# mLSTM and latent-attention layers with gated feed-forward blocks, prompt and samples

A Trainium2 kernel in Tile, and a series of changes to it. Each change is traced through the code, then its result is given.

The kernel runs 1024 prompt tokens and 8 sample tokens, 1032 columns in all, through an mLSTM layer, a latent-attention layer and their feed-forward blocks. Weights and activations are split into a float32r high part and a remainder, and `mm3` adds three TensorE products per 128-row slice in PSUM, for three chunks of `CW` = 344 columns. ScalarE makes the high parts and the table functions, VectorE and GpSimd make the remainders and the elementwise work, and DMAs load weights and spill intermediates to DRAM scratch. In `mlstm`, chunk generators are interleaved with the projections in `fill`, so that TensorE has work while a chunk is open. Tiles come from tagged pools with a fixed number of slots, and the dependencies tracked on those tiles order the engines.

## The inputs

The reference program's inputs, by name, type and shape:

~~~text
x_prompt: float32 [1, 1024, 1024]
x_sample: float32 [8, 1, 1024]
state_mlstm_C: float32 [1, 8, 8, 64, 128]
state_mlstm_n: float32 [1, 8, 8, 64]
state_mlstm_m: float32 [1, 8, 8]
cache_latent: float32 [1, 640, 128, 256]
cache_k_rope: float32 [1, 640, 128, 64]
page_table: int32 [8, 64]
norm_mix: float32 [2, 1024]
norm_ffn: float32 [2, 1024]
norm_final: float32 [1024]
mlstm_w_in: float32 [1, 1024, 3088]
mlstm_b_gates: float32 [1, 16]
mlstm_g_head: float32 [1, 1024]
mlstm_w_out: float32 [1, 1024, 1024]
mla_w_in: float32 [1, 1024, 704]
mla_g_q: float32 [1, 384]
mla_g_kv: float32 [1, 256]
mla_w_uq: float32 [1, 384, 1536]
mla_w_uk: float32 [1, 256, 1024]
mla_w_uv: float32 [1, 256, 1024]
mla_w_o: float32 [1, 1024, 1024]
ffn_w_gate_up: float32 [2, 1024, 5632]
ffn_w_down: float32 [2, 2816, 1024]
~~~

## The kernel

This version passes the check below. Parts that the changes do not touch are left out, as marked.

~~~python
from contextlib import ExitStack
import numpy as np
import concourse.bass as bass
import concourse.tile as tile
from concourse import mybir
from concourse._compat import with_exitstack
F32 = mybir.dt.float32
F32R = mybir.dt.float32r
I32 = mybir.dt.int32
AF = mybir.ActivationFunctionType
ALU = mybir.AluOpType
AX = mybir.AxisListType
PSUM = bass.MemoryType.PSUM
DRAM = bass.MemoryType.DRAM
P = 128
D = 1024
KT = D // P
S = 1024
NS = 8
T = S + NS
NCH = 3
CW = T // NCH
EPS = 1e-6
DFF = 2816
NF = DFF // P
L = 128
NCK = S // L
QL = 384
KVL = 256
SCALE = (128 + 64) ** -0.5
PAST = 8192
BIG = 1e30
C_ID, C_MM, C_MA, C_SL, C_W0, C_MC, C_PM, C_L8, C_QS, C_SI, C_SA, C_M1, C_M2 = np.cumsum(
    [0, 128, 128, 128, 128, 8, 2, 1, 1, 4, 128, 128, 32]).tolist()
C_END = C_M2 + 64
QW = T // 4
ORDER = "R0 P0 P1 R2 P2 t0 R4 P3 t2 P4 R6 P5 t4 P6 P7 t6 A0"
LOADS = "0w1W234567"
START = "T0 T1 T2 C0 M00 T3 T4 T5 C1 M10 M01 T6 T7 S C2 M11 M02 M12"
NONE, DBL, LATE = (0, 31, 30), (3, 11, 27), 30
def host_tables():
# ... lines 42 to 55 left out
    c[:8, C_M1:C_M1 + 32] = np.tile((h[:, None] // 2) == np.arange(4)[None, :], (1, 8))
    c[:8, C_M2:C_M2 + 64] = np.tile(h[:, None] == np.arange(8)[None, :], (1, 8))
# ... lines 58 to 63 left out
class Kern:
    def __init__(self, ctx, tc, io):
        self.ctx, self.tc, self.nc = ctx, tc, tc.nc
        self.__dict__.update(io)
        self.n = 0
    def pool(self, name, bufs=1, side=None, space=None):
        kw = {}
        if side:
            kw["side"] = side
        if space is not None:
            kw["space"] = space
        if space is None:
            kw["reuse_waits"] = "tile"
        return self.tc.alloc_tile_pool(name=name, bufs=bufs, **kw)
    def t(self, pool, shape, tag, dt=F32, bufs=None):
        self.n += 1
        return pool.tile(shape, dt, tag=tag, name=f"{tag}{self.n}", **({"bufs": bufs} if bufs else {}))
    def split(self, hi, lo, src, g=None, lo_eng=None):
        nc = self.nc
        e = lo_eng or nc.vector
        if g is None:
            ins = nc.scalar.activation(hi, src, AF.Copy)
            e.tensor_tensor(lo, src, hi.bitcast(F32), op=ALU.subtract)
        else:
            ins = nc.scalar.activation(hi, src, AF.Copy, scale=g)
            e.scalar_tensor_tensor(lo, src, g, hi.bitcast(F32), op0=ALU.mult, op1=ALU.subtract)
        return ins
    def split_g(self, pool, hi, lo, ps, shape):
        nc = self.nc
        x = self.t(pool, shape, "spl", bufs=2)
        nc.scalar.activation(hi, ps, AF.Copy)
        nc.scalar.copy(x, ps)
        nc.gpsimd.tensor_tensor(lo, x, hi.bitcast(F32), op=ALU.subtract)
    def mm3(self, ps, wh, wl, xh, xl, start, stop):
        mm = self.nc.tensor.matmul
        mm(ps, wh, xh, start=start, stop=False)
        mm(ps, wh, xl, start=False, stop=False)
        mm(ps, wl, xh, start=False, stop=stop)
    def load_w(self, src, nk, m):
        nc = self.nc
        raw = self.t(self.wp, [P, KT * P], "wr")[:, : nk * m].rearrange("p (k m) -> p k m", m=m)
        nc.sync.dma_start(raw, src)
        return self.split_w(raw, nk, m)
    def split_w(self, raw, nk, m, lo_eng=None):
        wh = self.t(self.wp, [P, KT * P], "wh", F32R)[:, : nk * m]
        wl = self.t(self.wp, [P, KT * P], "wl", F32R)[:, : nk * m]
        r = raw.rearrange("p k m -> p (k m)")
        self.split(wh, wl, r, lo_eng=lo_eng)
        f = lambda a: a.rearrange("p (k m) -> p k m", m=m)
        return f(wh), f(wl)
    def wsrc(self, w, r0, nk, c0, m):
        return w[r0: r0 + nk * P, c0: c0 + m].rearrange("(k p) m -> p k m", p=P)
    def linear(self, w, x, nk, m, emit, tags=None, chunks=range(NCH)):
        wh, wl = w
        xh, xl = x
        for c in chunks:
            cs = slice(c * CW, (c + 1) * CW)
            ps = self.mmt((tags or self.TAGS)[c])[:m, :CW]
            for k in range(nk):
                self.mm3(ps, wh[:, k, :], wl[:, k, :], xh[:, k, cs], xl[:, k, cs], k == 0, k == nk - 1)
            emit(c, cs, ps)
    def ahead(self, w, x, nk, m):
        r = []
        self.linear(w, x, nk, m, lambda *a: r.append(a))
        return r
    def rsqrt(self, pool, v, shape, tag):
        V = self.nc.vector
        y = self.t(pool, shape, tag + "y")
        u = self.t(pool, shape, tag + "u")
        V.tensor_scalar(y.bitcast(I32), v.bitcast(I32), 1, None, op0=ALU.logical_shift_right)
        V.tensor_scalar(y.bitcast(I32), y.bitcast(I32), -1.0, float(0x5F3759DF), op0=ALU.mult, op1=ALU.add)
        for _ in range(3):
            V.scalar_tensor_tensor(u, y, -0.5, y, op0=ALU.mult, op1=ALU.mult)
            V.tensor_tensor(u, u, v, op=ALU.mult)
            V.scalar_tensor_tensor(y, u, 1.5, y, op0=ALU.add, op1=ALU.mult)
        return y
    def newton(self, y, u, v):
        nc = self.nc
        nc.vector.tensor_tensor(u, y, y, op=ALU.mult)
        nc.vector.tensor_tensor(u, u, v, op=ALU.mult)
        nc.vector.tensor_scalar(u, u, -0.5, 1.5, op0=ALU.mult, op1=ALU.add)
        nc.vector.tensor_tensor(y, y, u, op=ALU.mult)
    def prep(self, xh, xl, x, g, ss, k, cs, lo_eng=None):
        self.split(xh[:, k, cs], xl[:, k, cs], x[:, k, cs], g, lo_eng)
        self.squares(ss[:, cs], x[:, k, cs], k == 0)
    def squares(self, acc, x, first):
        nc = self.nc
        if first:
            nc.scalar.activation(acc, x, AF.Square)
        else:
            sq = self.t(self.nt, [P, CW], "sq")
            nc.scalar.activation(sq, x, AF.Square)
            nc.gpsimd.tensor_tensor(acc, acc, sq, op=ALU.add)
    def rs_of(self, rs, n, out=None):
        nc = self.nc
        V = nc.vector
        ps = self.tp()[:, :QW]
        for j in range(4):
            nc.tensor.matmul(ps[32 * j:32 * j + 32], self.ones[:, 0:32], rs[:, j * QW:(j + 1) * QW], start=True, stop=True)
        v = self.t(self.nt, [P, QW], "rsv")
        V.tensor_scalar(v, ps, 1.0 / n, EPS, op0=ALU.mult, op1=ALU.add)
        y = self.rsqrt(self.nt, v, [P, QW], "rs")
        for j in range(4):
            ps = self.tp()[:, :QW]
            nc.tensor.matmul(ps, self.ct[:, C_QS + j:C_QS + j + 1].to_broadcast([P, P]), y, start=True, stop=True)
            nc.scalar.copy((rs if out is None else out)[:, j * QW:(j + 1) * QW], ps)
    def setup(self):
        nc = self.nc
        self.gp = self.pool("const")
        self.wp = self.pool("weights", bufs=2)
        self.dp = self.pool("scratch", space=DRAM)
        self.zp = self.pool("z", side="right")
# ... lines 176 to 185 left out
        nc.sync.dma_start(gn[:o], self.gains)
        self.psum(sc=4, mm=2, ss=2)
        ps = self.tp()
        nc.tensor.transpose(ps[:, :o], gn[:o], self.ident[:o, :o])
# ... lines 190 to 193 left out
    def psum(self, **tags):
        if getattr(self, "pp", None):
            self.pp.release()
        self.pp = self.pool("ps", space=PSUM) if tags else None
        self.ptags = tags
    TAGS = ("sc", "sc", "mm")
    def mmt(self, tag="mm"):
        return self.t(self.pp, [P, 512], tag, bufs=self.ptags[tag])
    def tp(self):
        return self.mmt("ss")
    def gcol(self, o):
        return self.g[:, o:o + 1]
    def new_z(self, pool):
        return (self.t(pool, [P, KT, T], "zh", F32R), self.t(pool, [P, KT, T], "zl", F32R))
    def load_x(self):
        nc = self.nc
        V = nc.vector
# ... lines 211 to 214 left out
        X = self.t(xp0, [P, KT, T], "x")
# ... lines 216 to 220 left out
        def chunk(c):
            cs = slice(c * CW, (c + 1) * CW)
            for k in range(KT):
                ins = self.split(z[0][:, k, cs], z[1][:, k, cs], X[:, k, cs], self.gcol(self.G_MIX + k))
            with self.tc.issue_after(ins.ins):
                for t in range(3 * c, min(3 * c + 3, 8)):
                    nc.scalar.activation(junk, xn[t], AF.Square, accum_out=ss[:, t:t + 1])
            if c == 0:
                w0.extend(self.split_w(w[j], KT, P, nc.gpsimd) for j in range(2))
        def products(j, c):
            self.linear(w0[j], z, KT, P, lambda c, cs, ps: early.append((j, c, cs, ps)), chunks=(c,))
        def rows(t):
            for hf in range(2):
                ps = self.tp()
                for j in range(4):
                    nc.tensor.transpose(ps[:, j * P:(j + 1) * P], xn[t][:, (hf * 4 + j) * P:(hf * 4 + j + 1) * P], self.ident)
                src = ps.rearrange("p (j t) -> p j t", j=4)
                (nc.scalar.copy if hf and t < 3 else V.tensor_copy)(X[:, hf * 4:hf * 4 + 4, t * P:(t + 1) * P], src)
        def rest():
            ps = self.tp()
            for k in range(KT):
                nc.tensor.transpose(ps[:, k * NS:(k + 1) * NS], xs[:, k * P:(k + 1) * P], self.ident[:NS, :NS])
            V.tensor_copy(X[:, :, S:], ps[:, :KT * NS].rearrange("p (k b) -> p k b", b=NS))
        xn = [self.t(xp0, [P, D], f"xn{t}") for t in range(8)]
        load = lambda t: nc.sync.dma_start(xn[t], self.x_prompt[0, t * P:(t + 1) * P, :])
        w = [self.t(self.wp, [P, KT * P], "wr").rearrange("p (k m) -> p k m", m=P) for _ in range(2)]
        for x in LOADS:
            if x in "wW":
                j = "wW".index(x)
                nc.sync.dma_start(w[j], self.wsrc(self.mlstm_w_in[0], 0, KT, j * P, P))
            else:
                load(int(x))
        nc.sync.dma_start(xs, self.x_sample[:, 0, :])
        w0, early = [], []
        for op in START.split():
            a = [int(i) for i in op[1:]]
            {"T": rows, "S": rest, "C": chunk, "M": products}[op[0]](*a)
        nc.scalar.activation(junk[:NS], xs, AF.Square, accum_out=ss[:NS, 8:9])
        u, y = (self.t(xp0, [P, 9], "rs" + i) for i in "uy")
        V.tensor_scalar(ss, ss, 1.0 / D, EPS, op0=ALU.mult, op1=ALU.add)
        nc.scalar.activation(u, ss, AF.Sqrt)
        V.reciprocal(y, u)
        self.newton(y, u, ss)
        for h in range(3):
            ps = self.tp()
            n = 4 if h < 2 else 1
            w = 512 if h < 2 else NS
            for j in range(n):
                t = h * 4 + j
                m = P if t < 8 else NS
                nc.tensor.matmul(ps[:, j * P:j * P + m], y[:, t:t + 1].to_broadcast([P, P]), self.ident[:, :m], start=True, stop=True)
            nc.scalar.copy(rs[:, h * 512:h * 512 + w], ps[:, :w])
        nc.gpsimd.dma_start(self.x_d, X)
        xp0.release()
        return z, rs, early
    def mlstm(self, xz, rs, early):
        nc = self.nc
        w_in = self.mlstm_w_in[0]
        p1 = self.pool("m1")
        v = self.t(p1, [P, 8, T], "v")
        bcol = self.t(p1, [8, 2], "bcol")
        pq = self.pool("mqk")
        q = self.t(pq, [P, 4, T], "q")
        k = self.t(pq, [P, 4, T], "k")
        pg = self.pool("mg")
        gi = self.t(pg, [8, T], "gi")
        lf = self.t(pg, [8, T], "lf")
        graw = self.t(pg, [P, KT, 40], "graw")
        nc.gpsimd.memset(graw, 0.0)
        nc.sync.dma_start(graw[:, :, 0:8], self.wsrc(w_in, 0, KT, 3072, 8))
        nc.sync.dma_start(graw[:, :, 32:40], self.wsrc(w_in, 0, KT, 3080, 8))
        with nc.allow_non_contiguous_dma(reason="16 values"):
            nc.sync.dma_start(bcol, self.mlstm_b_gates[0].rearrange("(g h) -> h g", g=2))
        def ev_gate(c, cs, ps):
            nc.vector.tensor_tensor(gi[:, cs], ps[0:8], rs[0:8, cs], op=ALU.mult)
            nc.vector.tensor_tensor(lf[:, cs], ps[32:40], rs[32:40, cs], op=ALU.mult)
        proj = lambda c0, ev, tg=None: self.linear(self.load_w(self.wsrc(w_in, 0, KT, c0, P), KT, P), xz, KT, P, ev, tg)
        def ev_q(j):
            def ev(c, cs, ps):
                nc.vector.tensor_tensor(q[:, j, cs], ps, rs[:, cs], op=ALU.mult)
            return ev
        for j, c, cs, ps in early:
            ev_q(j)(c, cs, ps)
        for j in range(2, 4):
            proj(j * P, ev_q(j))
        for j in range(4):
            def ev(c, cs, ps):
                nc.vector.scalar_tensor_tensor(k[:, j, cs], ps, 0.125, rs[:, cs], op0=ALU.mult, op1=ALU.mult)
            proj(512 + j * P, ev)
        self.linear(self.split_w(graw, KT, 40), xz, KT, 40, ev_gate)
        self.gates(p1, pg, gi, lf, bcol)
        def proj_v(j):
            def ev(c, cs, ps):
                nc.vector.tensor_tensor(v[:, j, cs], ps, rs[:, cs], op=ALU.mult)
            proj(1024 + j * P, ev)
        for j in range(4):
            proj_v(j)
        pg.release()
        o_d = self.t(self.dp, [P, 8, T], "o_d")
        pi = self.pool("mi")
        ms = self.pool("ms")
        def proj_o(c):
            def ev(i, cs, ps):
                ot = self.t(pi, [P, CW], "ot", bufs=2)
                nc.vector.tensor_tensor(ot, ps, rs[:, cs], op=ALU.mult)
                nc.scalar.activation(ot, ot, AF.Tanh, scale=0.5)
                nc.gpsimd.tensor_tensor(ot, ot, self.gcol(self.G_HEAD + c).to_broadcast([P, CW]), op=ALU.mult)
                nc.gpsimd.dma_start(o_d[:, c, cs], ot)
            proj(2048 + c * P, ev, ("mm", "mm", "mm"))
        self.C = []
        for hg in range(2):
            C = self.t(pi, [P, 4, 129], f"C{hg}")
            nc.gpsimd.memset(C, 0.0)
            self.C.append(C)
        fill = [(proj_v, j) for j in range(4, 8)] + [(proj_o, j) for j in range(8)]
        last = None
        for i in range(16):
            g = self.mlstm_chunk(pi, i % 8, i // 8, q, k, v)
            next(g)
            if i in (1,2,3,5,6,8,9,11,12,13,14,15):
                f, j = fill.pop(0)
                f(j)
            if last:
                next(last, None)
            last = g
            if i == 7:
                smp = self.mlstm_sample(ms, q, k, v)
            if i >= 7:
                for _ in range(2 if i < 10 else 1):
                    next(smp, None)
        next(last, None)
        for _ in smp:
            pass
        ms.release()
        pi.release()
        pq.release()
        self.rp.release()
        z = self.new_z(self.zp)
        pz = self.pool("mz")
        for c in range(NCH):
            cs = slice(c * CW, (c + 1) * CW)
            for h in range(8):
                og = self.t(pz, [P, CW], "og", bufs=6)
                nc.sync.dma_start(og, o_d[:, h, cs])
                nc.vector.scalar_tensor_tensor(og, og, self.gcol(self.G_HEAD + h), v[:, h, cs], op0=ALU.add, op1=ALU.mult)
                self.split(z[0][:, h, cs], z[1][:, h, cs], og, lo_eng=nc.gpsimd if h % 3 == 2 else None)
        pz.release()
        p1.release()
        return z
    def gates(self, p1, pg, gi, lf, bcol):
        nc = self.nc
        V = nc.vector
        tmp = self.t(pg, [8, T], "gt")
        V.tensor_scalar(gi, gi, bcol[:, 0:1], None, op0=ALU.add)
        V.tensor_scalar(lf, lf, bcol[:, 1:2], None, op0=ALU.add)
        nc.scalar.activation(tmp, lf, AF.Abs)
        nc.scalar.activation(tmp, tmp, AF.Exp, scale=-1.0)
        nc.scalar.activation(tmp, tmp, AF.Ln, bias=1.0)
        V.scalar_tensor_tensor(lf, lf, 0.0, tmp, op0=ALU.min, op1=ALU.subtract)
        self.gs = self.t(p1, [8, 2, NS], "gs")
        V.tensor_copy(self.gs[:, 0], gi[:, S:])
        V.tensor_copy(self.gs[:, 1], lf[:, S:])
        b = self.t(pg, [8, S], "gb")
        G = self.t(pg, [8, S], "gG")
        wi = self.t(pg, [8, S], "gw")
        p3 = self.t(pg, [96, S], "p3")
        nc.gpsimd.memset(p3, 0.0)
        a, ws, em = p3[0:8], p3[32:40], p3[64:72]
        for c in range(NCK):
            s = slice(c * L, (c + 1) * L)
            V.tensor_tensor_scan(b[:, s], lf[:, s], lf[:, s], 0.0, op0=ALU.add, op1=ALU.bypass)
        V.tensor_tensor(a, gi[:, :S], b, op=ALU.subtract)
        for c in range(NCK):
            s = slice(c * L, (c + 1) * L)
            V.tensor_tensor_scan(G[:, s], a[:, s], a[:, s], -BIG, op0=ALU.max, op1=ALU.max)
        ck = lambda x: x.rearrange("h (c l) -> h c l", l=L)
        last = lambda x: ck(x)[:, :, L - 1]
        bL = self.t(pg, [8, NCK], "bL")
        aL = self.t(pg, [8, NCK], "aL")
        mm = self.t(p1, [8, NCK + 1], "gm")
        V.tensor_copy(bL, last(b))
        V.tensor_tensor(aL, last(G), bL, op=ALU.add)
        V.memset(mm[:, 0:1], 0.0)
        V.tensor_tensor_scan(mm[:, 1:], bL, aL, 0.0, op0=ALU.add, op1=ALU.max)
        mp = mm[:, 0:NCK].unsqueeze(2).to_broadcast([8, NCK, L])
        V.tensor_tensor(ck(G), ck(G), mp, op=ALU.max)
        V.tensor_tensor(b, b, G, op=ALU.add)
        nc.scalar.activation(em, b, AF.Exp, scale=-1.0)
        V.tensor_tensor(ck(wi), mp, ck(G), op=ALU.subtract)
        nc.scalar.activation(wi, wi, AF.Exp)
        gl = self.t(pg, [8, NCK], "gl")
        V.tensor_copy(gl, last(G))
        V.tensor_tensor(ck(ws), ck(a), gl.unsqueeze(2).to_broadcast([8, NCK, L]), op=ALU.subtract)
        nc.scalar.activation(ws, ws, AF.Exp)
        self.G_d = self.t(self.dp, [8, S], "G_d")
        self.wi_d = self.t(self.dp, [8, S], "wi_d")
        nc.sync.dma_start(self.G_d, G)
        nc.sync.dma_start(self.wi_d, wi)
        with nc.allow_non_contiguous_dma(reason="8 values"):
            nc.sync.dma_start(self.m_p.rearrange("a b h -> h (a b)"), mm[:, NCK:NCK + 1])
        self.tok = self.t(p1, [P, NCK, 3, 8], "tok")
        for hf in range(2):
            ps = self.tp()
            for j in range(4):
                c = hf * 4 + j
                nc.tensor.transpose(ps[:, j * 96:(j + 1) * 96], p3[:, c * L:(c + 1) * L], self.ident[:96, :96])
            V.tensor_copy(self.tok[:, hf * 4:hf * 4 + 4], ps[:, :384].rearrange("p (j i r) -> p j i r", j=4, i=3)[:, :, :, 0:8])
    def mlstm_chunk(self, pi, c, hg, q, k, v):
        nc = self.nc
        V = nc.vector
# ... lines 431 to 436 left out
        for hh in range(2):
            src = self.wi_d.rearrange("(hp hh) s -> hh hp s", hh=2)[hh, j2, s]
            nc.sync.dma_start(wb[hh * 64:(hh + 1) * 64], src.unsqueeze(0).to_broadcast([64, 2, L]))
        a_t, ws_t, em_t = (self.tok[:, c, r, h4] for r in range(3))
        E = Gb
        for h in range(4):
            V.scalar_tensor_tensor(E[:, h], Gb[:, h], a_t[:, h:h + 1], self.ct[:, C_MM:C_MM + P], op0=ALU.subtract, op1=ALU.max)
        nc.scalar.activation(E, E, AF.Exp, scale=-1.0)
        for hh in range(2):
# ... lines 446 to 462 left out
        C = self.C[hg]
# ... lines 464 to 515 left out
    def mlstm_sample(self, pi, q, k, v):
        nc = self.nc
        V = nc.vector
# ... lines 519 to 585 left out
        def products(b, Ct):
            ps = self.tp()[:, 0:8]
            for j in range(4):
                nc.tensor.matmul(ps[:, 2 * j:2 * j + 2], Ct[:, j], qm[:, b, j], start=True, stop=True)
            V.tensor_copy(hq[:, b], ps)
# ... lines 591 to 618 left out
    def out_proj(self, w, z, gbase, last=False):
# ... lines 620 to 623 left out
        X = self.t(self.xpool, [P, KT, T], "x")
        self.nt = self.pool("nt")
        if last:
            self.fz = self.pool("fz")
        xz = self.new_z(self.fz)
        rs = self.t(self.fz, [P, T], "rs")
        for d in range(KT):
            (nc.gpsimd if last else nc.sync).dma_start(X[:, d], self.x_d[:, d])
        for d in range(KT):
            def ev(c, cs, ps):
                nc.vector.tensor_tensor(X[:, d, cs], X[:, d, cs], ps, op=ALU.add)
                self.prep(xz[0], xz[1], X, self.gcol(gbase + d), rs, d, cs)
            self.linear(self.w0 if last and d == 0 else self.load_w(self.wsrc(w, 0, KT, d * P, P), KT, P), z, KT, P, ev)
        wg = self.ffn_w_gate_up[1 if last else 0]
        self.lead = self.ahead(self.load_w(self.wsrc(wg, 0, KT, 0, P), KT, P), xz, KT, P)
        self.rs_of(rs, D)
        self.zp.release()
        if last:
            self.p2.release()
        return X, xz, rs
    def ffn(self, layer, X, z, rs, done):
        nc = self.nc
        V = nc.vector
# ... lines 647 to 649 left out
        groups = (5, 5, 4, 4, 4)
        for gi, ng in enumerate(groups):
            ah, al = [], []
            for f in range(f0, f0 + ng):
# ... lines 654 to 658 left out
                def ev_g(c, cs, ps):
                    g1 = self.t(fp, [P, CW], "g1", bufs=2)
                    V.tensor_tensor(g1, ps, rs[:, cs], op=ALU.mult)
                    nc.scalar.activation(g1, g1, AF.Silu)
                    sg[c] = self.t(fp, [P, CW], "sg", bufs=4)
                    nc.gpsimd.tensor_tensor(sg[c], g1, rs[:, cs], op=ALU.mult)
                def ev_u(c, cs, ps):
                    V.tensor_tensor(sg[c], ps, sg[c], op=ALU.mult)
                    self.split(h[:, cs], l[:, cs], sg[c], lo_eng=nc.gpsimd)
                if f == 0:
                    for a in self.lead:
                        ev_g(*a)
                else:
                    self.linear(self.load_w(self.wsrc(wg, 0, KT, f * P, P), KT, P), z, KT, P, ev_g)
                self.linear(self.load_w(self.wsrc(wg, 0, KT, DFF + f * P, P), KT, P), z, KT, P, ev_u)
            last = gi == len(groups) - 1
            if last and layer == 1:
                self.fz.release()
                self.finish(wd, f0, ng, ah, al, X)
                break
            for d in range(KT):
                wh, wl = self.load_w(self.wsrc(wd, f0 * P, ng, d * P, P), ng, P)
                for c in range(NCH):
                    cs = slice(c * CW, (c + 1) * CW)
                    ps = self.mmt(self.TAGS[c])[:, :CW]
                    for j in range(ng):
                        self.mm3(ps, wh[:, j], wl[:, j], ah[j][:, cs], al[j][:, cs], j == 0, j == ng - 1)
                    V.tensor_tensor(X[:, d, cs], X[:, d, cs], ps, op=ALU.add)
                    if last:
                        done(d, cs)
            f0 += ng
        fp.release()
    def mla(self, z, rs):
        nc = self.nc
        V = nc.vector
        w_in = self.mla_w_in[0]
        p2 = self.p2 = self.pool("m2", side="right")
        kk = self.t(p2, [P, S], "kk", F32R)
        kl = self.t(p2, [P, S], "kl", F32R)
        self.ckS = self.t(p2, [P, 2, NS], "ckS")
        self.krS = self.t(p2, [64, NS], "krS")
        self.idx = self.t(p2, [P, 64], "idx", I32)
        self.pc = self.pool("m3", side="right")
        ckh = self.t(self.pc, [P, 2, S], "ckh", F32R)
        ckl = self.t(self.pc, [P, 2, S], "ckl", F32R)
        cqp = self.pool("cq", side="right")
        cqh = self.t(cqp, [P, 3, T], "cqh", F32R)
        cql = self.t(cqp, [P, 3, T], "cql", F32R)
        rc = self.t(cqp, [P, T], "rc")
        rn = self.t(cqp, [P, T], "rn")
        rq = self.t(cqp, [P, T], "rq")
        wT = self.t(cqp, [P, 8, 2, P], "wT")
        mt = self.nt = self.pool("mt", side="right")
        kf = self.t(mt, [P, 2, T], "kf")
        rf = self.t(mt, [64, T], "rf")
        rtab = self.t(mt, [P, T], "rtab")
        nc.sync.dma_start(rc, self.rope_t[:, 0])
        nc.sync.dma_start(rn, self.rope_t[:, 1])
        s2 = self.t(mt, [P, T], "s2")
        def ev_k(j):
            def ev(c, cs, ps):
                V.tensor_tensor(kf[:, j, cs], ps, rs[:, cs], op=ALU.mult)
                self.squares(s2[:, cs], kf[:, j, cs], j == 0)
            return ev
        def ev_q(j):
            def ev(c, cs, ps):
                f = self.t(mt, [P, CW], "cf", bufs=3)
                V.tensor_tensor(f, ps, rs[:, cs], op=ALU.mult)
                self.squares(rq[:, cs], f, j == 0)
                self.split(cqh[:, j, cs], cql[:, j, cs], f, self.gcol(self.G_Q + j))
            return ev
        def ev_r(c, cs, ps):
            tr = self.t(mt, [P, CW], "tr")
            V.tensor_tensor(tr, ps, rs[:, cs], op=ALU.mult)
            V.tensor_tensor(rf[:, cs], tr[0:64], rc[0:64, cs], op=ALU.mult)
            V.tensor_tensor(tr[0:64], tr[64:P], rn[64:P, cs], op=ALU.mult)
            V.tensor_tensor(rf[:, cs], rf[:, cs], tr[0:64], op=ALU.add)
            w = slice(c * CW, min((c + 1) * CW, S))
            for o in (0, 64):
                nc.scalar.activation(kk[o:o + 64, w], rf[:, w], AF.Copy)
                V.tensor_tensor(kl[o:o + 64, w], rf[:, w], kk[0:64, w].bitcast(F32), op=ALU.subtract)
        lw = lambda c0, m: self.load_w(self.wsrc(w_in, 0, KT, c0, m), KT, m)
        for a in self.lead:
            ev_k(0)(*a)
        self.linear(lw(QL + P, P), z, KT, P, ev_k(1))
        self.page_index(mt)
        wr = self.t(self.wp, [P, KT * P], "wr").rearrange("p (k m) -> p k m", m=P)
        src = self.wsrc(w_in, 0, KT, QL + KVL, 64)
        for d, o, w in ((0, 0, 64), (64, 32, 32), (96, 0, 32)):
            nc.sync.dma_start(wr[:, :, d:d + w], src[:, :, o:o + w])
        self.linear(self.split_w(wr, KT, P), z, KT, P, ev_r)
        self.rs_of(s2, KVL)
        for c in range(NCH):
            cs = slice(c * CW, (c + 1) * CW)
            w = slice(c * CW, min((c + 1) * CW, S))
            for j in range(2):
                V.scalar_tensor_tensor(kf[:, j, cs], kf[:, j, cs], self.gcol(self.G_KV + j), s2[:, cs], op0=ALU.mult, op1=ALU.mult)
                self.split(ckh[:, j, w], ckl[:, j, w], kf[:, j, w], lo_eng=nc.gpsimd)
        for j in range(3):
            self.linear(lw(j * P, P), z, KT, P, ev_q(j))
        V.tensor_copy(self.krS, rf[:, S:])
        V.tensor_copy(self.ckS, kf[:, :, S:])
        wuk = []
        for f in range(2):
            w = self.t(self.wp, [P, KT * P], "wr")
            nc.sync.dma_start(w, self.mla_w_uk[0][f * P:(f + 1) * P, :])
            wuk.append(w)
        for h in range(0, 8, 2):
            ps = self.tp().rearrange("p (i f c) -> p i f c", i=2, f=2)
            for i in range(2):
                for f in range(2):
                    nc.tensor.transpose(ps[:, i, f], wuk[f][:, (h + i) * P:(h + i + 1) * P], self.ident)
            nc.scalar.copy(wT[:, h:h + 2], ps)
        for t in range(4):
            ps = self.tp().rearrange("p (i c) -> p i c", i=2)
            for i in range(2):
                for j in range(2):
                    nc.tensor.transpose(ps[:, i, j * P:(j + 1) * P], kf[:, j, (2 * t + i) * P:(2 * t + i + 1) * P], self.ident)
            lo = self.t(mt, [P, 2, 256], "lo", bufs=2)
            nc.scalar.copy(lo, ps)
            nc.gpsimd.dma_start(self.lat_p[0, 0, 2 * t * P:(2 * t + 2) * P].rearrange("(i p) c -> p i c", p=P), lo)
        ps = self.tp().rearrange("p (i c) -> p i c", i=8)
        for t in range(8):
            nc.tensor.transpose(ps[:, t], rf[:, t * P:(t + 1) * P], self.ident[0:64, 0:64])
        ro = self.t(mt, [P, 2, 256], "lo", bufs=2).rearrange("p i (j c) -> p (i j) c", c=64)
        nc.scalar.copy(ro, ps)
        nc.gpsimd.dma_start(self.kr_p[0, 0].rearrange("(i p) c -> p i c", p=P), ro)
        self.rs_of(rq, QL)
        nc.gpsimd.tensor_tensor(rc, rc, rq, op=ALU.mult)
        V.tensor_tensor(rn, rn, rq, op=ALU.mult)
        ps = self.tp()
        for j in range(2):
# ... lines 791 to 795 left out
        nc.gpsimd.dma_start(self.kr_s[0, :, 0], so[:, 256:320])
        self.cn_d = self.t(self.dp, [NS, KVL], "cn_d")
        nc.gpsimd.dma_start(self.cn_d, so[:, 0:256])
        mt.release()
        self.fz.release()
        self.pq = self.pool("mq")
        self.pe = self.pool("me")
        self.o_d = self.t(self.dp, [P, 8, S], "ot_d")
        z = self.attention(ckh, ckl, kk, kl, cqp, (cqh, cql, rc, rn, rq, wT))
        for p in (self.to, self.pb, self.pe, self.pq):
            p.release()
        return z
    def page_index(self, tmp):
        nc = self.nc
        V = nc.vector
        tb = self.t(tmp, [8, 64], "tb", I32)
        with nc.allow_non_contiguous_dma(reason="512 page numbers"):
            nc.sync.dma_start(tb.rearrange("j (b g) -> j b g", g=8), self.page_table.rearrange("b (g j) -> j b g", j=8))
        tf = self.t(tmp, [8, 64], "tf")
        V.tensor_copy(tf, tb)
        ps = self.tp()
        nc.tensor.matmul(ps[:, 0:64], self.ct[0:8, C_SI:C_SI + P], tf, start=True, stop=True)
        V.tensor_scalar(self.idx, ps[:, 0:64], 16.0, self.ct[:, C_PM:C_PM + 1], op0=ALU.mult, op1=ALU.add)
    def queries(self, qs, cq):
        nc = self.nc
        V = nc.vector
        cqh, cql, rc, rn, rq, wT = cq
        self.qn_d = self.t(self.dp, [8, 2, P, S], "qn_d")
        self.qr_d = self.t(self.dp, [8, P, S], "qr_d")
# ... lines 825 to 827 left out
        def weights(parts):
            raw = self.t(self.wp, [P, KT * P], "wr")[:, : 3 * P].rearrange("p (k m) -> p k m", m=P)
            for dst, c0, m in parts:
                nc.sync.dma_start(raw[:, :, dst:dst + m], self.wsrc(wuq, 0, 3, c0, m))
            return self.split_w(raw, 3, P)
        def rotary(h):
            ra = self.t(qs, [P, T], "ra", bufs=2)
            rb = self.t(qs, [P, T], "rb", bufs=2)
            def ev(c, cs, ps):
                nc.scalar.copy(ra[:, cs], ps)
            self.linear(weights([(i * 64, (h + i) * 192 + P, 64) for i in range(2)]), (cqh, cql), 3, P, ev)
            for i in range(4):
                nc.scalar.dma_start(rb[i * 32:i * 32 + 32], ra[(i ^ 1) * 32:(i ^ 1) * 32 + 32])
            return ra, rb
        def rotate(h, ra, rb):
            x = [self.t(qs, [P, S], f"qr{i}", F32R, bufs=1) for i in range(2)]
            for c in range(NCH):
                cs = slice(c * CW, (c + 1) * CW)
                w = slice(c * CW, min((c + 1) * CW, S))
                nc.gpsimd.tensor_tensor(ra[:, cs], ra[:, cs], rc[:, cs], op=ALU.mult)
                V.tensor_tensor(rb[:, cs], rb[:, cs], rn[:, cs], op=ALU.mult)
                V.tensor_tensor(ra[:, cs], ra[:, cs], rb[:, cs], op=ALU.add)
                for i in range(2):
                    me, ot = slice(i * 64, i * 64 + 64), slice(64 - i * 64, 128 - i * 64)
                    nc.scalar.activation(x[i][me, w], ra[me, w], AF.Copy)
                    V.tensor_tensor(x[i][ot, w], ra[me, w], x[i][me, w].bitcast(F32), op=ALU.subtract)
            for i in range(2):
                stores.append(lambda i=i: nc.sync.dma_start(self.qr_d[h + i], x[i].bitcast(F32)))
                V.tensor_copy(self.qrS[:, h + i], ra[i * 64:i * 64 + 64, S:])
        def plain(h):
            def ev(c, cs, ps):
                f = self.t(qs, [P, CW], "qf", bufs=3)
                V.tensor_tensor(f, ps, rq[:, cs], op=ALU.mult)
                n = min(CW, S - c * CW)
                w = slice(c * CW, c * CW + n)
                x = self.t(qs, [P, 2, CW], "qx", F32R, bufs=6)[:, :, :n]
                self.split(x[:, 0], x[:, 1], f[:, :n], lo_eng=nc.gpsimd if c == 1 else None)
                stores.append(lambda: nc.sync.dma_start(self.qn_d[h, :, :, w].rearrange("i p s -> p i s"), x.bitcast(F32)))
                if n < CW:
                    V.tensor_copy(self.qnS[:, h], f[:, n:])
            self.linear(weights([(0, h * 192, P)]), (cqh, cql), 3, P, ev)
# ... lines 869 to 885 left out
    def sample_query(self, tq, wT):
        nc = self.nc
        V = nc.vector
# ... lines 889 to 918 left out
    def attention(self, ckh, ckl, kk, kl, cqp, cq):
        nc = self.nc
        V = nc.vector
# ... lines 922 to 924 left out
        cw = 512
        def small_w(src, nk, m):
            raw = self.t(pe, [P, 512], "swr", bufs=1)[:, : nk * m].rearrange("p (k m) -> p k m", m=m)
            nc.sync.dma_start(raw, src)
            wh = self.t(pe, [P, 512], "swh", F32R, bufs=1)[:, : nk * m]
            wl = self.t(pe, [P, 512], "swl", F32R, bufs=1)[:, : nk * m]
            self.split(wh, wl, raw.rearrange("p k m -> p (k m)"))
            f = lambda a: a.rearrange("p (k m) -> p k m", m=m)
            return f(wh), f(wl)
        late = []
        def load_q(h, G):
            g = slice(G * 256, G * 256 + 256)
            q = self.t(pe, [P, 2, 256], "q", F32R, bufs=3)
            x = self.t(pe, [P, 256], "qrr", F32R, bufs=3)
            nc.sync.dma_start(q.bitcast(F32), self.qn_d[h, :, :, g].rearrange("i p s -> p i s"))
            nc.sync.dma_start(x.bitcast(F32), self.qr_d[h, :, g])
            return q, x
# ... lines 942 to 973 left out
        def drain(g):
            for _ in g:
                pass
# ... lines 977 to 1119 left out
    def sample_unit(self, b, u):
        nc = self.nc
        V = nc.vector
# ... lines 1123 to 1191 left out
    def rows_bias(self, psb, m):
        nc = self.nc
        ps = psb()
        mc = self.t(self.pr, [1, 16, 8], "mc", bufs=2)
        nc.vector.tensor_copy(mc, m.unsqueeze(1).to_broadcast([1, 16, 8]))
        nc.tensor.matmul(ps[:, 0:1], mc.rearrange("o x h -> o (x h)"), self.negs, start=True, stop=True)
        nb = self.t(self.pr, [P, 1], "nb", bufs=3)
        nc.vector.tensor_copy(nb, ps[:, 0:1])
        return nb
# ... lines 1201 to 1226 left out
    def finish(self, wd, f0, ng, ah, al, X):
        nc = self.nc
        V = nc.vector
        fp = self.pool("fin")
        SS = self.t(fp, [P, 9 * P], "ss")
        nc.gpsimd.memset(SS[:, T:], 0.0)
        n = ng * P
        W = []
# ... lines 1235 to 1246 left out
        def norm(tiles):
            ps = self.tp()
            v, u, r = (self.t(fp, [P, 3], x, bufs=2) for x in "vur")
            for i, t in enumerate(tiles):
                nc.tensor.matmul(ps[:, i:i + 1], SS[:, t * P:(t + 1) * P], self.ones[:, 0:1], start=True, stop=True)
            V.tensor_scalar(v, ps[:, 0:3], 1.0 / D, EPS, op0=ALU.mult, op1=ALU.add)
            nc.scalar.activation(u, v, AF.Sqrt)
            V.reciprocal(r, u)
            self.newton(r, u, v)
            return r
# ... lines 1257 to 1302 left out
        def to_mla(d, cs):
            nonlocal z2, rs2
            if z2 is None:
                z2 = self.new_z(self.fz)
                rs2 = self.t(self.nt, [P, T], "rs2")
            self.prep(z2[0], z2[1], X, self.gcol(self.G_MIX + 8 + d), rs2, d, cs)
            if cs.stop == T:
                nc.sync.dma_start(self.x_d[:, d], X[:, d])
# ... lines 1311 to 1323 left out
def kernel_body(ctx: ExitStack, tc: tile.TileContext, io):
    Kern(ctx, tc, io).run()
_INS = ["x_prompt", "x_sample", "state_mlstm_C", "state_mlstm_n", "state_mlstm_m", "cache_latent", "cache_k_rope",
# ... lines 1327 to 1329 left out
_GAINS = ["norm_mix", "norm_ffn", "norm_final", "mlstm_g_head", "mla_g_q", "mla_g_kv"]
_OUTS = [("y_p", (1, S, D)), ("y_s", (NS, 1, D)), ("C_p", (1, 1, 8, 64, 128)), ("n_p", (1, 1, 8, 64)), ("m_p", (1, 1, 8)),
         ("C_s", (1, NS, 8, 64, 128)), ("n_s", (1, NS, 8, 64)), ("m_s", (1, NS, 8)),
         ("lat_p", (1, 1, S, KVL)), ("kr_p", (1, 1, S, 64)), ("lat_s", (1, NS, 1, KVL)), ("kr_s", (1, NS, 1, 64))]
def kernel(**inputs):
# ... lines 1335 to 1342 left out
    for name, a in given.items():
        arrays[f"in_{name}_dram"] = a
        io[name] = nc.dram_tensor(f"in_{name}_dram", a.shape, mybir.dt.from_np(a.dtype), kind="ExternalInput").ap()
    for name, shape in _OUTS:
        io[name] = nc.dram_tensor(f"out_{name}_dram", shape, F32, kind="ExternalOutput").ap()
# ... lines 1348 to 1352 left out
~~~

## The check

Each version is built for the chip and then run in the instruction-level simulator with its race detector on. The run must end, and the outputs must be finite and agree with the reference within bounds. A version can fail by a data race (a PSUM bank conflict among them), a semaphore race, a deadlock, NaN or inf, wrong values, a read of memory that it has not written, or a refusal by the build. The simulator fills memory that was never written with NaN and refuses most reads of bytes that still belong to an earlier tile. Tile gives a tile its slot at its first write; tiles of one tag take their slots in the order in which the code first writes them, while other ready work may be reordered; a deadlock over slots is found when the kernel is built.

## Change 1, to the kernel above

~~~diff
--- before.py
+++ after.py
@@ -122,6 +122,22 @@
             for k in range(nk):
                 self.mm3(ps, wh[:, k, :], wl[:, k, :], xh[:, k, cs], xl[:, k, cs], k == 0, k == nk - 1)
             emit(c, cs, ps)
+    def narrow(self, raw, m, o, x, tag, emit):
+        nc = self.nc
+        mm = nc.tensor.matmul
+        xh, xl = x
+        w = self.t(self.wp, [P, KT * P], tag, F32R)[:, : KT * (o + m)].rearrange("p (k m) -> p k m", m=o + m)
+        if o > m:
+            nc.gpsimd.memset(w[:, :, m:o].bitcast(F32), 0.0)
+        self.split(w[:, :, :m], w[:, :, o:], raw)
+        for c in range(NCH):
+            cs = slice(c * CW, (c + 1) * CW)
+            ps = self.mmt(self.TAGS[c])[:o + m, :CW]
+            for k in range(KT):
+                ops = [(ps, w[:, k], xh[:, k, cs]), (ps[:m], w[:, k, :m], xl[:, k, cs])]
+                for i, a in enumerate(ops if k < KT - 1 else ops[::-1]):
+                    mm(*a, start=k == i == 0, stop=k == KT - 1 and i == 1)
+            emit(c, cs, ps)
     def ahead(self, w, x, nk, m):
         r = []
         self.linear(w, x, nk, m, lambda *a: r.append(a))
@@ -292,8 +308,11 @@
         with nc.allow_non_contiguous_dma(reason="16 values"):
             nc.sync.dma_start(bcol, self.mlstm_b_gates[0].rearrange("(g h) -> h g", g=2))
         def ev_gate(c, cs, ps):
-            nc.vector.tensor_tensor(gi[:, cs], ps[0:8], rs[0:8, cs], op=ALU.mult)
-            nc.vector.tensor_tensor(lf[:, cs], ps[32:40], rs[32:40, cs], op=ALU.mult)
+            for g, r in ((gi, 0), (lf, 32)):
+                lo = self.t(pg, [8, CW], "glo", bufs=2)
+                nc.scalar.copy(lo, ps[64 + r:72 + r])
+                nc.vector.tensor_tensor(lo, ps[r:r + 8], lo, op=ALU.add)
+                nc.vector.tensor_tensor(g[:, cs], lo, rs[0:8, cs], op=ALU.mult)
         proj = lambda c0, ev, tg=None: self.linear(self.load_w(self.wsrc(w_in, 0, KT, c0, P), KT, P), xz, KT, P, ev, tg)
         def ev_q(j):
             def ev(c, cs, ps):
@@ -307,7 +326,7 @@
             def ev(c, cs, ps):
                 nc.vector.scalar_tensor_tensor(k[:, j, cs], ps, 0.125, rs[:, cs], op0=ALU.mult, op1=ALU.mult)
             proj(512 + j * P, ev)
-        self.linear(self.split_w(graw, KT, 40), xz, KT, 40, ev_gate)
+        self.narrow(graw, 40, 64, xz, "wh", ev_gate)
         self.gates(p1, pg, gi, lf, bcol)
         def proj_v(j):
             def ev(c, cs, ps):
@@ -337,7 +356,7 @@
         for i in range(16):
             g = self.mlstm_chunk(pi, i % 8, i // 8, q, k, v)
             next(g)
-            if i in (1,2,3,5,6,8,9,11,12,13,14,15):
+            if i in (1, 2, 4, 5, 7, 8, 9, 11, 12, 13, 14, 15):
                 f, j = fill.pop(0)
                 f(j)
             if last:
@@ -729,10 +748,14 @@
             return ev
         def ev_r(c, cs, ps):
             tr = self.t(mt, [P, CW], "tr")
+            f = rf[:, cs]
             V.tensor_tensor(tr, ps, rs[:, cs], op=ALU.mult)
-            V.tensor_tensor(rf[:, cs], tr[0:64], rc[0:64, cs], op=ALU.mult)
-            V.tensor_tensor(tr[0:64], tr[64:P], rn[64:P, cs], op=ALU.mult)
-            V.tensor_tensor(rf[:, cs], rf[:, cs], tr[0:64], op=ALU.add)
+            V.tensor_tensor(f, tr[0:64], tr[64:P], op=ALU.add)
+            for i in range(2):
+                me, ot = slice(i * 32, i * 32 + 32), slice(32 - i * 32, 64 - i * 32)
+                V.tensor_tensor(tr[me], rf[ot, cs], rn[ot, cs], op=ALU.mult)
+            V.tensor_tensor(f, f, rc[0:64, cs], op=ALU.mult)
+            V.tensor_tensor(f, f, tr[0:64], op=ALU.subtract)
             w = slice(c * CW, min((c + 1) * CW, S))
             for o in (0, 64):
                 nc.scalar.activation(kk[o:o + 64, w], rf[:, w], AF.Copy)
@@ -742,11 +765,9 @@
             ev_k(0)(*a)
         self.linear(lw(QL + P, P), z, KT, P, ev_k(1))
         self.page_index(mt)
-        wr = self.t(self.wp, [P, KT * P], "wr").rearrange("p (k m) -> p k m", m=P)
-        src = self.wsrc(w_in, 0, KT, QL + KVL, 64)
-        for d, o, w in ((0, 0, 64), (64, 32, 32), (96, 0, 32)):
-            nc.sync.dma_start(wr[:, :, d:d + w], src[:, :, o:o + w])
-        self.linear(self.split_w(wr, KT, P), z, KT, P, ev_r)
+        wr = self.t(self.wp, [P, KT * P], "wr")[:, :KT * 64].rearrange("p (k m) -> p k m", m=64)
+        nc.sync.dma_start(wr, self.wsrc(w_in, 0, KT, QL + KVL, 64))
+        self.narrow(wr, 64, 64, z, "wh", ev_r)
         self.rs_of(s2, KVL)
         for c in range(NCH):
             cs = slice(c * CW, (c + 1) * CW)
~~~

The change adds `narrow`, which puts the high and low weight parts side by side in one stationary operand, routes the gate and rotary-key projections through it, rewrites `ev_gate` and `ev_r`, and moves two fill steps. Two things are to be checked: whether `narrow` accumulates every product once into the `ps` rows its callers add, and whether `ev_r` applies `rc` and `rn` with the right rows and signs.

For the gates `w` holds 104 columns per `k`: high parts in 0:40, zeros from `memset` in 40:64, low parts in 64:104. Each `k` issues a 104-row product with `xh` and a 40-row product with `xl`. At `k` 0 the wide one is first and carries `start`, which, by the Trainium skill's PSUM page, clears the written bits of every quadrant it writes; the other 15 accumulate. Reversing `ops` at the last `k` only puts `stop` on the wide one. Rows 0:8 and 32:40 hold high×(`xh`+`xl`), rows 64:72 and 96:104 low×`xh`, the pairs `ev_gate` adds.

For the rotary key the pair is `tr[0:64]` and `tr[64:P]`, so `f` is the whole unrotated key, and both `rn` products read it before `rc` multiplies it. `rotate` applies one `rn` to two heads 64 rows apart, so its rows repeat every 64; a rotation gives the two 32-row halves opposite signs. Subtracting `rn[ot, cs]` therefore equals the replaced addition.

Twelve pops still serve twelve entries, with `proj_v(7)` at step 5, before `smp` and the first `hg` 1 chunk; at steps 4 and 7, as at 3 and 6, two chunks wait at their first yield.

Verdict: it passes the check.

Result: the version passed the check.

## Change 2, to the kernel above

~~~diff
--- before.py
+++ after.py
@@ -729,10 +729,14 @@
             return ev
         def ev_r(c, cs, ps):
             tr = self.t(mt, [P, CW], "tr")
+            f = rf[:, cs]
             V.tensor_tensor(tr, ps, rs[:, cs], op=ALU.mult)
-            V.tensor_tensor(rf[:, cs], tr[0:64], rc[0:64, cs], op=ALU.mult)
-            V.tensor_tensor(tr[0:64], tr[64:P], rn[64:P, cs], op=ALU.mult)
-            V.tensor_tensor(rf[:, cs], rf[:, cs], tr[0:64], op=ALU.add)
+            V.tensor_tensor(f, tr[0:64], tr[64:P], op=ALU.add)
+            for i in range(2):
+                me, ot = slice(i * 32, i * 32 + 32), slice(32 - i * 32, 64 - i * 32)
+                V.tensor_tensor(tr[me], rf[ot, cs], rn[ot, cs], op=ALU.mult)
+            V.tensor_tensor(f, f, rc[0:64, cs], op=ALU.mult)
+            V.tensor_tensor(f, f, tr[0:64], op=ALU.subtract)
             w = slice(c * CW, min((c + 1) * CW, S))
             for o in (0, 64):
                 nc.scalar.activation(kk[o:o + 64, w], rf[:, w], AF.Copy)
~~~

The change rewrites `ev_r` to add the two halves of `tr` into `rf`, form the rotated term from `rf` and `rn`, and subtract it, leaving the projection feeding it as printed. Two things are to be checked: whether rows 64 to 127 of `ps`, as `wr` lays them out, are the addend that `ev_r` needs, and whether `rn[ot, cs]` with the final subtraction gives the rotary sign for each half.

The three DMAs fill `wr` columns 0:64 from source columns 0:64, columns 64:96 from 32:64 and columns 96:128 from 0:32. `linear` runs all three products of `mm3` into every one of the 128 rows. With x the scaled key and r below 32, `tr` row r is x[r], row 64+r is x[32+r] and row 96+r is x[r]. Rows 64 to 127 are thus the complete key with its halves exchanged.

`V.tensor_tensor(f, tr[0:64], tr[64:P], op=ALU.add)` makes both `f[r]` and `f[32+r]` equal to x[r]+x[32+r]. The loop then overwrites `tr[0:64]`, and no later line reads `tr[64:P]`, so the separate halves are not used again.

The sign at the second place is right: `rotate` shows `rn` repeating every 64 rows, a rotation needs opposite signs in the two halves, and subtracting `rn[ot, cs]` adds `rn[me, cs]`. It rotates a sum, however. Even where the sine is zero, row r receives x[r]+x[32+r] instead of x[r]. `rf` goes on to `kk`, `kl`, `kr_p` and `self.krS`, so the rotary keys and the attention built on them are wrong.

Verdict: it gives wrong values.

Result: the version gave wrong values.

~~~text
output 0 (1, 1024, 1024): relative error 3.993e-01 (under 2e-2 is asked for); farthest at (0, 594, 873): -57.27093505859375 for 45.031368255615234
output 1 (8, 1, 1024): relative error 9.827e-04 (under 2e-2 is asked for); farthest at (4, 0, 1008): 13.200663566589355 for 13.540706634521484
output 2 (1, 1, 8, 64, 128): relative error 3.911e-06 (under 2e-2 is asked for); farthest at (0, 0, 7, 27, 42): 6.005655288696289 for 6.005724906921387
output 3 (1, 1, 8, 64): relative error 4.065e-06 (under 2e-2 is asked for); farthest at (0, 0, 1, 57): -1.529873251914978 for -1.529882550239563
output 4 (1, 1, 8): relative error 1.278e-06 (under 2e-2 is asked for); farthest at (0, 0, 2): 6.228549957275391 for 6.228559494018555
[cut]
~~~

## Change 3, on top of change 1

~~~diff
--- before.py
+++ after.py
@@ -765,9 +765,11 @@
             ev_k(0)(*a)
         self.linear(lw(QL + P, P), z, KT, P, ev_k(1))
         self.page_index(mt)
-        wr = self.t(self.wp, [P, KT * P], "wr")[:, :KT * 64].rearrange("p (k m) -> p k m", m=64)
-        nc.sync.dma_start(wr, self.wsrc(w_in, 0, KT, QL + KVL, 64))
-        self.narrow(wr, 64, 64, z, "wh", ev_r)
+        wr = self.t(self.wp, [P, KT * P], "wr").rearrange("p (k m) -> p k m", m=P)
+        src = self.wsrc(w_in, 0, KT, QL + KVL, 64)
+        for d, o, w in ((0, 0, 64), (64, 32, 32), (96, 0, 32)):
+            nc.sync.dma_start(wr[:, :, d:d + w], src[:, :, o:o + w])
+        self.linear(self.split_w(wr, KT, P), z, KT, P, ev_r)
         self.rs_of(s2, KVL)
         for c in range(NCH):
             cs = slice(c * CW, (c + 1) * CW)
~~~

The change loads the rotary-key weights into a 128-column `wr` by three DMAs and projects them with `split_w` and `linear` instead of `narrow`, keeping the current `ev_r`. Two things are to be checked: whether the `ps` rows that `linear` produces are the two summands `ev_r` adds into `f`, and whether the three DMAs write every column of `wr` that `split_w` reads.

`ev_r` computes `V.tensor_tensor(f, tr[0:64], tr[64:P], op=ALU.add)`. In the version it starts from, `narrow` leaves high×(`xh`+`xl`) of key column r in row r and low×`xh` of the same column in row 64+r, so the sum is one complete column. `linear` instead runs `mm3` with `wh` and `wl` of all 128 columns, and every row receives its three products. Row r is already complete, and rows 64:96 and 96:128 are complete products of source columns 32:64 and 0:32.

With x the scaled key and r below 32, `f[r]` is x[r]+x[32+r], and `f[32+r]` is the same number. The following lines rotate this sum by `rn` and `rc`, and `rf` carries it into `kk`, `kl`, `kr_p` and `self.krS`.

The three DMAs write 64+32+32 = 128 columns for each of 8 slices, which is all 1024 that `split_w` reads. No unwritten byte enters. The numbers are finite, but the rotary key is the sum of its two halves, so the keys and the attention scores are wrong.

Verdict: it gives wrong values.

Result: the version gave wrong values.

~~~text
output 0 (1, 1024, 1024): relative error 3.993e-01 (under 2e-2 is asked for); farthest at (0, 594, 873): -57.27082824707031 for 45.03192901611328
output 1 (8, 1, 1024): relative error 9.833e-04 (under 2e-2 is asked for); farthest at (4, 0, 1008): 13.200648307800293 for 13.54084587097168
output 2 (1, 1, 8, 64, 128): relative error 3.196e-06 (under 2e-2 is asked for); farthest at (0, 0, 7, 27, 51): 5.903626918792725 for 5.90369987487793
output 3 (1, 1, 8, 64): relative error 3.393e-06 (under 2e-2 is asked for); farthest at (0, 0, 7, 27): 0.4663171172142029 for 0.46632564067840576
output 4 (1, 1, 8): relative error 8.964e-07 (under 2e-2 is asked for); farthest at (0, 0, 3): 3.054340362548828 for 3.054332733154297
[cut]
~~~

## Change 4, to the kernel above

~~~diff
--- before.py
+++ after.py
@@ -337,7 +337,7 @@
         for i in range(16):
             g = self.mlstm_chunk(pi, i % 8, i // 8, q, k, v)
             next(g)
-            if i in (1,2,3,5,6,8,9,11,12,13,14,15):
+            if i in (1, 2, 4, 5, 7, 8, 9, 11, 12, 13, 14, 15):
                 f, j = fill.pop(0)
                 f(j)
             if last:
~~~

The change alters the chunk indices at which `mlstm` pops a projection from `fill`, moving the pops at 3 and 6 to 4 and 7. Two things are to be checked: whether all of `proj_v(4)` to `proj_v(7)` are issued before `mlstm_chunk` with `hg` 1 and `mlstm_sample` read `v`, and whether the moved projections can obtain their PSUM and weight slots beside the open chunk generators.

`fill` holds `proj_v` for 4 to 7 and then eight `proj_o`, and the new tuple has twelve indices. Pops at 1, 2, 4 and 5 issue `proj_v(4)` to `proj_v(7)`, the pop at 7 issues `proj_o(0)`, and from step 8 every pop takes the entry it took already. `hg` is `i // 8`, so the first `hg` 1 chunk is created at step 8, and `smp` is created at step 7, below `f(j)`. All four writes to `v` precede both readers in the traced order, and the tracked dependencies hold the reads back.

A chunk gets one `next(g)` and one `next(last, None)`, so at `f(j)` chunks `i`-1 and `i` are the ones still to be resumed, each at its first yield. `proj_v(6)` meets that state at step 4 with chunks 3 and 4, just as it does at step 3 with 2 and 3, against the same 4 `sc` and 2 `mm` slots. Of the PSUM tags `proj_o(0)` takes only `mm`, and at step 7 `smp` is not yet open. A projection's PSUM and weight tiles are last read inside its own call, so its slots return without later code.

Verdict: it passes the check.

Result: the version passed the check.

## Change 5, on top of change 1

~~~diff
--- before.py
+++ after.py
@@ -356,7 +356,7 @@
         for i in range(16):
             g = self.mlstm_chunk(pi, i % 8, i // 8, q, k, v)
             next(g)
-            if i in (1, 2, 4, 5, 7, 8, 9, 11, 12, 13, 14, 15):
+            if i in (1,2,3,5,6,8,9,11,12,13,14,15):
                 f, j = fill.pop(0)
                 f(j)
             if last:
~~~

The change moves the `fill` pops at chunk indices 4 and 7 to 3 and 6, with `narrow` and its callers unchanged. Two things are to be checked: whether the moved projections can take their `sc`, `mm` and weight slots while chunk generators are suspended, and whether the twelve pops still empty `fill`, with `v` heads 4 to 7 written before `mlstm_chunk` and `mlstm_sample` read them.

At `f(j)` the chunk generators still to be resumed are `last`, which is chunk `i`-1, and `g`, which is chunk `i`. Each has had one `next`, and each is resumed once more, so both wait at the first yield. At step 3 those are chunks 2 and 3, and at step 4 they are 3 and 4; `proj_v(6)` therefore finds as many of the 4 `sc` and 2 `mm` slots held at either step. At step 6 `proj_o(0)` takes its PSUM tiles from `mm`, beside chunks 5 and 6, and `smp` does not exist before step 7. `load_w` takes one tile each of `wr`, `wh` and `wl` from two slots per tag, and their readers, like those of the PSUM tiles, lie inside the projection.

The tuple has twelve indices for the twelve entries of `fill`. `proj_v(4)` to `proj_v(7)` fall at 1, 2, 3 and 5, ahead of `smp` at step 7 and of the first `hg` 1 chunk at step 8. From step 8 the pops are unchanged. `narrow` runs before this loop, and its own `w` and `ps` tiles have their last readers there, so it holds no slot while a chunk is open.

Verdict: it passes the check.

Result: the version passed the check.
